# A change to a kernel

A Trainium2 kernel in raw Bass for eight cores. Each change is traced through the code before it is run; then its result is given, and at the end why.

## The inputs

From the reference program:

~~~python
D_MODEL = 1024
BATCH = 8
SEQ = 4096
DEPTH = 1
CHUNK = 64
SUB = 16
N_SUB = CHUNK // SUB
HG_DK = 128
HG_HEADS = D_MODEL // HG_DK
HG_DV = D_MODEL // HG_HEADS
HG_WIDTH = HG_HEADS * HG_DK
HG_VWIDTH = HG_HEADS * HG_DV
CONV_WIDTH = D_MODEL
CONV_TAPS = 31
FFN_HIDDEN = -(-8 * D_MODEL // (3 * 256)) * 256
DEEPNORM_ALPHA = (2 * DEPTH) ** 0.25
DEEPNORM_BETA = (8 * DEPTH) ** -0.25
LN_EPS = 1e-5
IN_WIDTH = 2 * HG_WIDTH + 2 * HG_VWIDTH + 2 * CONV_WIDTH + 2 * D_MODEL
IN_SPLITS = [HG_WIDTH,
             2 * HG_WIDTH,
             2 * HG_WIDTH + HG_VWIDTH,
             2 * HG_WIDTH + 2 * HG_VWIDTH,
             2 * HG_WIDTH + 2 * HG_VWIDTH + CONV_WIDTH,
             2 * HG_WIDTH + 2 * HG_VWIDTH + 2 * CONV_WIDTH,
             2 * HG_WIDTH + 2 * HG_VWIDTH + 2 * CONV_WIDTH + D_MODEL]
kernel_name = "hgrn2_conformer_conv_gated_hybrid"
def setup_inputs(seed: int = 0) -> dict:
    key = jax.random.key(seed)
    ks = jax.random.split(key, 20)
    f32 = jnp.float32
    def nrm(k, shape, scale):
        return jax.random.normal(k, shape, f32) * scale
    return {
        "x": jax.random.normal(ks[0], (BATCH, SEQ, D_MODEL), f32),
        "w_in": nrm(ks[1], (DEPTH, D_MODEL, IN_WIDTH), D_MODEL ** -0.5),
        "lb_param": nrm(ks[2], (DEPTH + 1, HG_WIDTH), 0.1),
        "hg_norm_g": 1.0 + nrm(ks[3], (DEPTH, HG_DV), 0.01),
        "w_hg_out": nrm(ks[4], (DEPTH, HG_VWIDTH, D_MODEL), HG_VWIDTH ** -0.5),
        "conv_w": nrm(ks[5], (DEPTH, CONV_TAPS, CONV_WIDTH), CONV_TAPS ** -0.5),
        "conv_b": nrm(ks[6], (DEPTH, CONV_WIDTH), 0.01),
        "conv_ln_g": 1.0 + nrm(ks[7], (DEPTH, CONV_WIDTH), 0.01),
        "conv_ln_b": nrm(ks[8], (DEPTH, CONV_WIDTH), 0.01),
        "w_conv_out": nrm(ks[9], (DEPTH, CONV_WIDTH, D_MODEL), CONV_WIDTH ** -0.5),
        "w_out": nrm(ks[10], (DEPTH, D_MODEL, D_MODEL), D_MODEL ** -0.5 * DEEPNORM_BETA),
        "ln1_g": 1.0 + nrm(ks[11], (DEPTH, D_MODEL), 0.01),
        "ln1_b": nrm(ks[12], (DEPTH, D_MODEL), 0.01),
        "w_ffn_in": nrm(ks[13], (DEPTH, D_MODEL, 2 * FFN_HIDDEN), D_MODEL ** -0.5),
        "w_ffn_out": nrm(ks[14], (DEPTH, FFN_HIDDEN, D_MODEL), FFN_HIDDEN ** -0.5 * DEEPNORM_BETA),
        "ln2_g": 1.0 + nrm(ks[15], (DEPTH, D_MODEL), 0.01),
        "ln2_b": nrm(ks[16], (DEPTH, D_MODEL), 0.01),
    }
~~~

## The kernel

This version passes the check below. Parts that the changes do not touch are left out, as marked.

~~~python
import numpy as np
from contextlib import ExitStack
import concourse.bass as bass
import concourse.mybir as mybir
from concourse.bass_utils import run_bass_kernel_spmd
F32 = mybir.dt.float32
BF16 = mybir.dt.bfloat16
AF = mybir.ActivationFunctionType
ALU = mybir.AluOpType
D = 1024
NH = 8
FFN = 2816
NJJ = FFN // 128
TAPS = 31
IN_W = 8192
ALPHA = 2.0 ** 0.25
LN_EPS = 1e-5
RMS_EPS = LN_EPS * 128.0
N_CORES = 8
SEQ = 4096
TS = 512
NST = SEQ // TS
GRAN = 256
ACT_SETS = {AF.Tanh: "A", AF.Silu: "A", AF.Ln: "B", AF.Exp: "B", AF.Sigmoid: "C"}
XLAT = 0.40
ACT_PEN = 2.6
ACT_HOLD = 0.0
DMA_RATE = 220000.0
class Prog:
    ENGS = ("pe", "act", "dve", "pool", "sp")
    SAME_SYNC = ("act", "dve", "pool")
    def __init__(self):
        self.ops = []
        self.lastw = {}
        self.readers = {}
        self.dsem_count = {}
        self.dsem_last = {}
        self.epoch = 0
    def add(self, eng, fn, reads=(), writes=(), dsem=None, dur=0.3, lat=0.0, tbl=None, nbytes=0, after=()):
        i = len(self.ops)
        deps = set(after)
        for r in reads:
            w = self.lastw.get(r)
            if w is not None:
                deps.add(w)
        for w_ in writes:
            lw = self.lastw.get(w_)
            if lw is not None:
                deps.add(lw)
            deps.update(self.readers.get(w_, ()))
        for r in reads:
            self.readers.setdefault(r, []).append(i)
        for w_ in writes:
            self.lastw[w_] = i
            self.readers[w_] = []
        deps.discard(i)
        op = dict(eng=eng, fn=fn, deps=deps, dsem=dsem, sig=False, dval=None, ep=self.epoch,
                  dur=dur, lat=lat, tbl=tbl, nbytes=nbytes)
        if dsem is not None:
            if dsem in self.dsem_last:
                deps.add(self.dsem_last[dsem])
            self.dsem_last[dsem] = i
            self.dsem_count[dsem] = self.dsem_count.get(dsem, 0) + 16
            op["dval"] = self.dsem_count[dsem]
        self.ops.append(op)
        return i
    def list_schedule(self):
        ops = self.ops
        n = len(ops)
        body = [i for i in range(n) if ops[i]["fn"] is not None]
        tailops = [i for i in range(n) if ops[i]["fn"] is None]
        succ = [[] for _ in range(n)]
        indeg = [0] * n
        for i in body:
            for d in ops[i]["deps"]:
                succ[d].append(i)
                indeg[i] += 1
        blev = [0.0] * n
        for i in reversed(body):
            m = 0.0
            for j in succ[i]:
                if blev[j] > m:
                    m = blev[j]
            op = ops[i]
            blev[i] = m + op["dur"] + op["lat"] + op["nbytes"] / DMA_RATE
        ready_t = [0.0] * n
        finish = [0.0] * n
        eng_free = {e: 0.0 for e in self.ENGS}
        dma_free = 0.0
        cur_tbl = None
        ready = {e: [] for e in self.ENGS}
        for i in body:
            if indeg[i] == 0:
                ready[ops[i]["eng"]].append(i)
        order = []
        left = len(body)
        while left:
            best = None
            for e in self.ENGS:
                lst = ready[e]
                if not lst:
                    continue
                if e == "act":
                    t_e = max(eng_free[e], min([ready_t[i] + (
                        ACT_HOLD if ops[i]["tbl"] not in (None, cur_tbl) else 0.0) for i in lst]))
                else:
                    t_e = max(eng_free[e], min([ready_t[i] for i in lst]))
                if best is None or t_e < best[0]:
                    best = (t_e, e)
            t_e, e = best
            lst = ready[e]
            cands = [i for i in lst if ready_t[i] <= t_e + 1e-9]
            if e == "act":
                now = [i for i in cands if ops[i]["tbl"] in (None, cur_tbl)]
                cands = now or cands
                i = max(cands, key=lambda q: (blev[q] - (ACT_PEN if (ops[q]["tbl"] not in (None, cur_tbl)) else 0.0), -q))
            else:
                i = max(cands, key=lambda q: (blev[q], -q))
            lst.remove(i)
            op = ops[i]
            dur = op["dur"]
            if e == "act" and op["tbl"] is not None and op["tbl"] != cur_tbl:
                dur += 1.3
                cur_tbl = op["tbl"]
            eng_free[e] = t_e + dur
            if op["dsem"] is not None:
                dma_free = max(dma_free, t_e + dur) + op["nbytes"] / DMA_RATE
                finish[i] = dma_free + op["lat"]
            else:
                finish[i] = t_e + dur + op["lat"]
            order.append(i)
            left -= 1
            for j in succ[i]:
                indeg[j] -= 1
                lat = 0.0 if ops[j]["eng"] == e and op["dsem"] is None else XLAT
                if finish[i] + lat > ready_t[j]:
                    ready_t[j] = finish[i] + lat
                if indeg[j] == 0:
                    ready[ops[j]["eng"]].append(j)
        order += tailops
        remap = {old: new for new, old in enumerate(order)}
        newops = [ops[i] for i in order]
        for op in newops:
            op["deps"] = {remap[d] for d in op["deps"]}
        self.ops = newops
        self.est_makespan = max(finish) if finish else 0.0
    def finalize(self):
        ops = self.ops
        for op in ops:
            keep = set()
            latest = {}
            for d in op["deps"]:
                dop = ops[d]
                if dop["dsem"] is not None:
                    keep.add(d)
                elif dop["eng"] != op["eng"] or op["eng"] in self.SAME_SYNC:
                    if d > latest.get(dop["eng"], -1):
                        latest[dop["eng"]] = d
            for d in latest.values():
                ops[d]["sig"] = True
                keep.add(d)
            op["deps"] = keep
        cnt = {}
        for op in ops:
            if op["dsem"] is None and op["sig"]:
                k = (op["eng"], op["ep"])
                cnt[k] = cnt.get(k, 0) + 1
                op["sval"] = cnt[k]
        self.max_sval = max(cnt.values()) if cnt else 0
        waited = {e: {} for e in self.ENGS}
        for op in ops:
            need = {}
            for d in op["deps"]:
                dop = ops[d]
                if dop["dsem"] is not None:
# ... lines 176 to 182 left out
            for key, val in need.items():
                if val > w.get(key, 0):
                    w[key] = val
                    waits.append((key, val))
            op["waits"] = waits
    def emit(self, block, esems, dsems):
        handles = {"pe": block.tensor, "act": block.scalar, "dve": block.vector,
                   "pool": block.gpsimd, "sp": block.sync}
        for ename in self.ENGS:
# ... lines 192 to 194 left out
            def body(eng, myops=myops, ename=ename):
                for op in myops:
                    for (kind, k), val in op["waits"]:
                        eng.wait_ge(dsems[k] if kind == "d" else esems[k], val)
                    if op["fn"] is None:
                        continue
                    inst = op["fn"](eng)
                    if op["dsem"] is not None:
                        inst.then_inc(dsems[op["dsem"]], 16)
                    elif op["sig"]:
                        inst.then_inc(esems[(ename, op["ep"])], 1)
            handles[ename](body)
class V:
    def __init__(self, ap, k):
        self.ap = ap
        self.k = k
    def r(self, pat, **kw):
        return V(self.ap.rearrange(pat, **kw), self.k)
    def bc(self, axis, shape):
        return V(self.ap.unsqueeze(axis).broadcast_to(shape), self.k)
class Tl:
    def __init__(self, nc, name, base, off, shape, dt):
        assert off % GRAN == 0
        self.esz = 4 if dt == F32 else 2
        n = 1
        for s in shape:
            n *= s
        self.bytes = n * self.esz
        self.off = off
        self.h = nc.alloc_sbuf_tensor_at("sb_" + name, [128] + list(shape), dt, offset=base + off)
        self.idx = np.arange(n).reshape(shape)
        self.cache = {}
    def __getitem__(self, sl):
        if not isinstance(sl, tuple):
            sl = (sl,)
        tag = str(sl)
        if tag not in self.cache:
            e = (self.off + self.idx[sl].ravel() * self.esz) // GRAN
            self.cache[tag] = [("m", int(g)) for g in np.unique(e)]
        return V(self.h[(slice(None),) + sl], self.cache[tag])
    def all(self):
        return self[tuple(slice(None) for _ in self.idx.shape)]
def fsz(ap):
    n = 1
    for d in ap.shape[1:]:
        n *= d
    return n
NPP = 64
NCST = 128 + 4 + TS
def build_nc():
    nc = bass.Bass("TRN2", target_bir_lowering=False)
    def din(name, shape):
        return nc.dram_tensor(name, shape, F32, kind="ExternalInput").ap()
    x_d = din("x", [SEQ, D])
    xt_d = din("xt", [NST, 128, 8 * TS])
    w1_d = din("w1", [NH, 6, 128, 1024])
    tp_d = din("tp", [8, 4, 128, 2048])
    wm_d = din("wm", [8, 128, 4 * 1024])
    wo_d = din("w_out", [D, D])
    f1_d = din("wf1", [NJJ, 128, 2048])
    f2_d = din("w_ffn_out", [FFN, D])
    pp_d = din("pp", [128, NPP])
    lnp_d = din("lnp", [128, 4, D])
    cst_d = din("cst", [128, NCST])
    out_d = nc.dram_tensor("out", [SEQ, D], F32, kind="ExternalOutput").ap()
    yD = nc.dram_tensor("yD", [8, 128, SEQ], F32, kind="Internal").ap()
    onD = nc.dram_tensor("onD", [128, NH, SEQ], BF16, kind="Internal").ap()
    mxD = nc.dram_tensor("mxD", [NST, 128, 8, TS], BF16, kind="Internal").ap()
    f1D = nc.dram_tensor("f1D", [NJJ, 128, 2048], BF16, kind="Internal").ap()
    P = Prog()
    es = ExitStack()
    with es:
        base = (nc.sbuf_base + 255) // 256 * 256
        room = nc.sbuf_usable_end - base
        K = 1024
        def tile(name, off, shape, dt):
            t = Tl(nc, name, base, int(off), shape, dt)
            assert t.off + t.bytes <= room, (name, t.off + t.bytes, room)
            return t
        class Bump:
            def __init__(self, at, end):
                self.at, self.end = int(at), int(end)
            def __call__(self, name, shape, dt):
                t = tile(name, self.at, shape, dt)
                self.at += (t.bytes + GRAN - 1) // GRAN * GRAN
                assert self.at <= self.end, (name, self.at, self.end)
                return t
        top = room // GRAN * GRAN
        c = Bump(0, 7 * K)
        identB = c("identB", [128], BF16)
        ones128 = c("ones128", [128], BF16)
        ones1024 = c("ones1024", [128], BF16)
        cst = c("cst", [NCST], F32)
        pp = c("pp", [NPP], F32)
        lbt = c("lbt", [4, NH], F32)
        st6 = [c(f"st{i}", [12], F32) for i in range(2)]
        mvs = [c(f"mv{i}", [2], F32) for i in range(2)]
        lgs = [c(f"lg{i}", [1], F32) for i in range(2)]
        rss = [c(f"rs{i}", [1], F32) for i in range(2)]
        mask = cst[0:128]
        e_rms = cst[128:129]
        e_ln = cst[129:130]
        e_ln4 = cst[130:131]
        scanmask = cst[132:132 + TS]
        xT = tile("xT", 7 * K, [NST, 8, TS], BF16)
        b = Bump(71 * K, top)
        NW = 10
        Wr = [b(f"W{i}", [8, 128], BF16) for i in range(NW)]
        Tp = [b(f"Tp{i}", [8, 2, 128], BF16) for i in range(4)]
        U2 = b("U2", [129, 32], BF16)
        Y2 = b("Y2", [32, 128], F32)
        YT = [b(f"YT{i}", [1024], F32) for i in range(4)]
        conv_end = b.at
        F = [[b(f"F{i}_{p}", [TS], F32) for i in range(4)] for p in range(2)]
# ... lines 309 to 324 left out
        NY = 11
# ... lines 326 to 332 left out
        un = [b2(f"un{i}", [8, TS], BF16) for i in range(2)]
        on = b2("on", [8, TS], BF16)
        wj = [tile(f"wj{i}", 71 * K + i * 8 * K, [4, 8, 128], BF16) for i in range(2)]
        b2 = Bump(conv_end, top)
        wj += [b2(f"wj{i}", [4, 8, 128], BF16) for i in range(2, 8)]
        mix = [b2(f"mix{i}", [TS], BF16) for i in range(4)]
        sab = [[b2(f"sab{i}_{q}", [TS], F32) for q in range(2)] for i in range(2)]
        wout = tile("wout", 7 * K, [8, D], BF16)
        wf2 = tile("wf2", 23 * K, [NJJ, D], BF16)
        lnt = tile("lnt", 71 * K, [4, D], F32)
        R = [tile(f"R{i}", Tp[0].off + i * 4 * K, [D], F32) for i in range(4)]
        mxi = [tile(f"mxi{i}", Tp[0].off + 16 * K + i * 8 * K, [8, TS], BF16) for i in range(2)]
        NF = 6
        f1r = [tile(f"f1r{i}", Tp[0].off + 32 * K + i * 4 * K, [2, 8, 128], BF16) for i in range(NF)]
        b3 = Bump(conv_end, top)
        actb = b3("actb", [NJJ, TS], BF16)
        hT = [b3(f"hT{i}", [8, TS], BF16) for i in range(2)]
        R += [b3(f"R{i}", [D], F32) for i in range(4, 8)]
        hb = [b3(f"hb{i}", [D], BF16) for i in range(2)]
        sg3 = [tile(f"sg{i}", 67 * K + i * 2 * K, [TS], F32) for i in range(2)]
        sg3 += [tile(f"sg{i}", 83 * K + i * 2 * K, [TS], F32) for i in range(2, 4)]
        psb = [es.enter_context(nc.psum_tensor(f"psb{i}", [128, 512], F32)) for i in range(8)]
        NEP = 8
        esems = {(e, ep): es.enter_context(nc.semaphore(f"s_{e}_{ep}"))
                 for e in ("pe", "act", "dve", "pool") for ep in range(NEP)}
        block = es.enter_context(nc.Block())
        def ks(*vs):
            out = []
            for v in vs:
                out += v.k
            return out
        def mm(out, lhsT, rhs, start, stop):
            o, l, r = out.ap, lhsT.ap, rhs.ap
            return P.add("pe", lambda e: e.matmul(o, lhsT=l, rhs=r, start=start, stop=stop), ks(lhsT, rhs), out.k,
                         dur=max(60, fsz(r)) / 2400.0 + 0.003, lat=0.15)
        def tr(out, in_):
            o, i, d = out.ap, in_.ap, identB.all().ap
            P.add("pe", lambda e: e.transpose(o, i, d), ks(in_, identB.all()), out.k, dur=0.06, lat=0.15)
        def act(out, in_, func, scale=None, bias=None):
            kw = {}
            rd = list(in_.k)
            ptr = 0
            for nm, v in (("scale", scale), ("bias", bias)):
                if v is None:
                    continue
                if isinstance(v, V):
                    kw[nm] = v.ap
                    rd += v.k
                    ptr += 1
                else:
                    kw[nm] = v
            o, i = out.ap, in_.ap
            return P.add("act", lambda e: e.activation(out=o, in_=i, func=func, **kw), rd, out.k,
                         dur=0.19 + fsz(o) / 1200.0 + 0.09 * ptr, tbl=ACT_SETS.get(func))
        def edur(eng, n, rate):
            return 0.16 + n / 960.0 / rate if eng == "dve" else 0.2 + n * 2.2 / 1200.0
        def tt(out, a, b_, op, eng="dve", rate=1.0):
            o, x, y = out.ap, a.ap, b_.ap
            return P.add(eng, lambda e: e.tensor_tensor(out=o, in0=x, in1=y, op=op), ks(a, b_), out.k,
                         dur=edur(eng, fsz(o), rate))
        def ts(out, a, s1, s2, op0, op1, eng="dve", rate=1.4):
            rd = list(a.k)
            sc = []
            for s in (s1, s2):
                if isinstance(s, V):
                    rd += s.k
                    sc.append(s.ap)
                else:
                    sc.append(s)
            o, x = out.ap, a.ap
            return P.add(eng, lambda e: e.tensor_scalar(out=o, in0=x, scalar1=sc[0], scalar2=sc[1], op0=op0, op1=op1),
                         rd, out.k, dur=(edur(eng, fsz(o), rate) if eng == "dve" else 0.2 + fsz(o) * 1.2 / 1200.0))
        def stt(out, a, s, b_, op0, op1, after=()):
            rd = ks(a, b_)
            if isinstance(s, V):
                rd += s.k
                sv = s.ap
            else:
                sv = s
            o, x, y = out.ap, a.ap, b_.ap
            return P.add("dve", lambda e: e.scalar_tensor_tensor(out=o, in0=x, scalar=sv, in1=y, op0=op0, op1=op1),
                         rd, out.k, dur=0.19 + fsz(o) / 960.0, after=after)
        def cp(out, in_, eng="dve", rate=1.0):
            if eng == "act":
                return act(out, in_, AF.Copy)
            o, i = out.ap, in_.ap
            return P.add(eng, lambda e: e.tensor_copy(out=o, in_=i), in_.k, out.k,
                         dur=(edur(eng, fsz(o), rate) if eng == "dve" else 0.2 + fsz(o) * 1.2 / 1200.0))
        def memset(out, val, eng="dve"):
            o = out.ap
            return P.add(eng, lambda e: e.memset(o, val), [], out.k, dur=0.1 + fsz(o) / 960.0)
        def vtr(out, in_):
            o, i = out.ap, in_.ap
            return P.add("dve", lambda e: e.transpose(out=o, in_=i), in_.k, out.k, dur=0.16 + fsz(o) / 960.0)
        dnames = []
        def dma(eng, out, in_, reads, writes, dsem, nbytes, after=()):
            if dsem not in dnames:
                dnames.append(dsem)
            return P.add(eng, lambda e: e.dma_start(out=out, in_=in_), reads, writes, dsem=dsem,
                         dur=(0.9 if eng == "pool" else 0.08), lat=2.0, nbytes=nbytes, after=after)
        def load(t, src, dsem, nbytes, cast=False, reads=(), after=()):
            return dma("pool" if cast else "sp", t.ap, src, list(reads), t.k, dsem, nbytes, after)
        ps_free = list(range(8))
        def newps():
            assert ps_free, "out of PSUM banks"
            i = ps_free.pop(0)
            return i
        def relps(*ids):
            for i in ids:
                assert i not in ps_free
                ps_free.append(i)
        def pv(i, a=0, z=512):
            return V(psb[i][:, a:z], [("ps", i)])
        def pv3(i, n):
            return V(psb[i][:].rearrange("p (a b) -> p a b", a=n), [("ps", i)])
        ctr = {}
        def ring(lst, name):
            i = ctr.get(name, 0)
            ctr[name] = i + 1
            return lst[i % len(lst)], i % len(lst)
        load(cst.all(), cst_d, "c0", 128 * NCST * 4)
        load(pp.all(), pp_d, "c1", 128 * NPP * 4)
        def wload(h, q):
            t, i = ring(Wr, "W")
            load(t.all(), w1_d[h, q].rearrange("p (k n) -> p k n", k=8), f"w{i}", 128 * 4096, cast=True)
            return t
        Wh = {}
        def xload(t, pieces):
            n = 8 // pieces
            for i in range(pieces):
                src = xt_d[t].rearrange("p (k n) -> p k n", k=8)[:, i * n:(i + 1) * n, :]
                load(xT[t, i * n:(i + 1) * n, :], src, f"x{t}_{i}", 128 * n * TS * 4, cast=True)
        Wh[("h", 0)] = [wload(0, 0)]
        xload(0, 4)
        Wh[("h", 0)] += [wload(0, q) for q in (1, 2, 3)]
        Wh[("g", 0)] = [wload(0, q) for q in (4, 5)]
        for t in range(1, NST):
            xload(t, 1)
        one = sgl[0]
        memset(one[0:128], 1.0 / 128.0)
        cp(ones128.all(), one[0:128])
        memset(one[128:256], 1.0 / 1024.0)
        cp(ones1024.all(), one[128:256])
        idf = sgl[1]
        memset(idf.all(), 0.0)
        memset(U2[0, :], 0.0)
        memset(Tb[0][0, :], 0.0)
        from_cst = V(cst.h[:, 0:128], cst[0:128].k)
        up = one[256:384]
        cp(up, from_cst)
        tt(idf[1:128], V(cst.h[:, 1:128], mask.k), V(cst.h[:, 0:127], mask.k), ALU.subtract)
        cp(idf[0:1], V(cst.h[:, 0:1], mask.k))
        cp(identB.all(), idf[0:128])
        lb0, lb1 = pp[0:8], pp[8:16]
        gn = pp[16:17]
        tt(lbt[3, :], lb0, lb1, ALU.subtract)
        act(lbt[0, :], lbt[3, :], AF.Sigmoid)
        ts(lbt[1, :], lbt[0, :], -0.5, 0.5, ALU.mult, ALU.add)
        ts(lbt[2, :], lbt[0, :], 0.5, -0.5, ALU.mult, ALU.add)
        ts(lbt[3, :], lbt[0, :], 0.5, 0.5, ALU.mult, ALU.add)
        def cbv(j):
            return pp[24 + j:25 + j]
        def cgv(j):
            return pp[32 + j:33 + j]
        def cbbv(j):
            return pp[40 + j:41 + j]
        last_pe = [0]
        def front(s):
            h, t = divmod(s, 8)
            p = s % 2
            if t == 0 and ("h", h) not in Wh:
                Wh[("h", h)] = [wload(h, q) for q in range(4)]
            wq, wf, wo, wi = Wh[("h", h)]
            F0, F1, F2, F3 = F[p]
            for (w, dst, fn) in ((wf, F1, AF.Tanh), (wq, F0, AF.Silu), (wo, og[p], AF.Silu)):
# ... lines 508 to 629 left out
        def conv(j):
# ... lines 631 to 641 left out
            for q4 in range(4):
# ... lines 643 to 646 left out
                yield
        def merged(gens):
            gens = list(gens)
            while gens:
                for g in list(gens):
                    try:
                        next(g)
                    except StopIteration:
                        gens.remove(g)
                        continue
                    yield
        def run(gens):
            for _ in merged(gens):
                pass
        def chain(*gens):
            for g in gens:
                yield from g
        def cast_f1(i, after):
            dma("pool", f1D[i], f1_d[i], [], [("f1D", i)], f"cf{i % 4}", 128 * 12288, after=[after])
        def lnconv(t):
# ... lines 667 to 694 left out
        def wmload(j):
            load(wj[j].all(), wm_d[j].rearrange("p (s k n) -> p s k n", s=4, k=8), f"wm{j}", 128 * 16384, cast=True)
        def onload(t):
            load(on.all(), onD[:, :, t * TS:(t + 1) * TS], "onl", 128 * 8192, reads=[("onD", t, h) for h in range(8)])
        def merge_tile(t):
# ... lines 700 to 719 left out
        P.epoch = 0
# ... lines 721 to 724 left out
        for s in range(64):
# ... lines 726 to 731 left out
            while gk < want:
                gg.append(glu(gk))
                gk += 1
                if gk % 8 == 0:
                    gg.append(conv(gk // 8 - 1))
            if gg:
                gens.append(chain(*gg))
            if s == 57:
                gens.append(lnconv(0))
            if s >= 8 and s % 2 == 0 and ncast < NJJ:
                cast_f1(ncast, last_pe[0])
                ncast += 1
            run(gens)
            if s == 62:
                wmload(0)
                wmload(1)
        while ncast < NJJ:
            cast_f1(ncast, last_pe[0])
            ncast += 1
        onload(0)
        for j in range(2, 8):
            wmload(j)
        for t in range(NST):
            P.epoch = 4 if t < 4 else 5
            gens = [merge_tile(t)]
            if t + 1 < NST:
                gens.append(lnconv(t + 1))
            if t == 2:
                load(wout.all(), wo_d.rearrange("(k p) n -> p k n", p=128), "wo", 128 * 32768, cast=True)
            if t >= 3:
                a, z = 4 * t - 12, 4 * t - 8
                load(wf2[a:z, :], f2_d[a * 128:z * 128, :].rearrange("(k p) n -> p k n", p=128), f"f2_{t}",
                     128 * 4096 * (z - a), cast=True)
            run(gens)
            if t + 1 < NST:
                onload(t + 1)
        load(lnt.all(), lnp_d, "lnt", 128 * 16384)
        load(wf2[20:22, :], f2_d[20 * 128:22 * 128, :].rearrange("(k p) n -> p k n", p=128), "f2_8", 128 * 8192, cast=True)
        f1q = []
        def f1load(t, jj):
            tl, i = ring(f1r, "f1r")
            load(tl.all(), f1D[jj].rearrange("p (s k n) -> p s k n", s=2, k=8), f"f1_{i}", 128 * 4096, reads=[("f1D", jj)])
            return tl
        def rload(t):
            for tb in range(4):
                i = (t % 2) * 4 + tb
                load(R[i].all(), x_d[t * TS + tb * 128:t * TS + tb * 128 + 128, :], f"r{i}", 128 * 4096)
        def mxload(t):
            load(mxi[t % 2].all(), mxD[t], f"mi{t % 2}", 128 * 8192, reads=[("mxD", t, j) for j in range(8)])
        def lnorm(r, gi, eps, hbt=None):
            q = ctr.get("ln", 0)
            ctr["ln"] = q + 1
            q %= 2
            s6, mv, lg, rs = st6[q], mvs[q], lgs[q], rss[q]
            for hf in range(2):
                o, i = s6[hf * 6:hf * 6 + 6], r[hf * 512:hf * 512 + 512]
                P.add("dve", lambda e, o=o.ap, i=i.ap: e.bn_stats(out=o, in_=i), i.k, o.k, dur=0.68)
            P.add("dve", lambda e, o=mv.all().ap, i=s6.all().ap: e.bn_aggr(out=o, in_=i), s6.all().k, mv.all().k, dur=0.2)
            act(lg.all(), mv[1:2], AF.Ln, bias=eps)
            act(rs.all(), lg.all(), AF.Exp, scale=-0.5)
            yield
            ts(r.all(), r.all(), mv[0:1], rs.all(), ALU.subtract, ALU.mult)
            tt(r.all(), r.all(), lnt[gi, :], ALU.mult)
            tt(r.all(), r.all(), lnt[gi + 1, :], ALU.add)
            if hbt is not None:
                cp(hbt.all(), r.all(), eng="act")
            yield
        def pre(t):
            rload(t)
            mxload(t)
            yield
            for tb in range(4):
                r = R[(t % 2) * 4 + tb]
                for hf in range(2):
                    ps = newps()
                    for kc in range(8):
                        mm(pv(ps), mxi[t % 2][kc, tb * 128:tb * 128 + 128], wout[kc, hf * 512:hf * 512 + 512],
                           kc == 0, kc == 7)
                    rv = r[hf * 512:hf * 512 + 512]
                    stt(rv, rv, 2.0 * ALPHA, pv(ps), ALU.mult, ALU.add)
                    relps(ps)
                    yield
                h_, _ = ring(hb, "hb")
                yield from lnorm(r, 0, e_ln4, h_)
                ps = newps()
                psv = V(psb[ps][:].bitcast(BF16), [("ps", ps)])
                for kc in range(8):
                    tr(V(psv.ap[:, kc * 128:kc * 128 + 128], psv.k), h_[kc * 128:kc * 128 + 128])
                cp(hT[t % 2][:, tb * 128:tb * 128 + 128], V(psv.ap.rearrange("p (a b) -> p a b", a=8), psv.k),
                   eng=("act" if tb % 2 else "dve"))
                relps(ps)
                yield
        def ffn1(t):
            for jj in range(NJJ):
                w = f1load(t, jj)
                pg, pu = newps(), newps()
                for (ps, si) in ((pg, 0), (pu, 1)):
                    for kc in range(8):
                        mm(pv(ps), w[si, kc, :], hT[t % 2][kc, :], kc == 0, kc == 7)
                sg, _ = ring(sg3, "sg3")
                act(sg.all(), pv(pg), AF.Silu)
                tt(actb[jj, :], sg.all(), pv(pu), ALU.mult)
                relps(pg, pu)
                yield
        def ffn2(t):
            for tb in range(4):
                i = (t % 2) * 4 + tb
                r = R[i]
                for hf in range(2):
                    ps = newps()
                    for kc in range(NJJ):
                        mm(pv(ps), actb[kc, tb * 128:tb * 128 + 128], wf2[kc, hf * 512:hf * 512 + 512],
                           kc == 0, kc == NJJ - 1)
                        if kc % 8 == 7:
                            yield
                    rv = r[hf * 512:hf * 512 + 512]
                    stt(rv, rv, ALPHA, pv(ps), ALU.mult, ALU.add)
                    relps(ps)
                    yield
                yield from lnorm(r, 2, e_ln)
                row = t * TS + tb * 128
                dma("sp", out_d[row:row + 128, :], r.all().ap, r.all().k, [], f"o{i}", 128 * 4096)
        P.epoch = 6
        run([pre(0)])
        for t in range(NST):
            P.epoch = 6 if t < 4 else 7
            gens = [chain(ffn1(t), ffn2(t))]
            if t + 1 < NST:
                gens.append(pre(t + 1))
            run(gens)
        dsems = {d: es.enter_context(nc.semaphore("d_" + d)) for d in dnames}
        P.add("sp", None)
        fin = P.ops[-1]
        P.list_schedule()
        P.finalize()
        print("list schedule: estimated makespan %.0f us, %d ops, max count %d, %d dma semaphores" % (
            P.est_makespan, len(P.ops), P.max_sval, len(dnames)))
        fin["waits"] = [(("d", f"o{i}"), P.dsem_count[f"o{i}"]) for i in range(8)]
        P.emit(block, esems, dsems)
    return nc
def make_consts():
    cst = np.zeros((128, NCST), np.float32)
    p = np.arange(128)[:, None]
    t = np.arange(128)[None, :]
    cst[:, 0:128] = (p <= t).astype(np.float32)
    cst[:, 128] = RMS_EPS
    cst[:, 129] = LN_EPS
    cst[:, 130] = 4.0 * LN_EPS
    m = np.zeros(TS, np.float32)
    m[::64] = 1.0
    cst[:, 132:132 + TS] = m
    return cst
def pack_params(lb_param, hg_norm_g, conv_b, conv_ln_g, conv_ln_b):
    pp = np.zeros((128, NPP), np.float32)
    pp[:, 0:16] = lb_param.reshape(2, NH, 128).transpose(2, 0, 1).reshape(128, 16)
    pp[:, 16] = hg_norm_g.reshape(128)
    pp[:, 24:32] = conv_b.reshape(8, 128).T
    pp[:, 32:40] = conv_ln_g.reshape(8, 128).T
    pp[:, 40:48] = conv_ln_b.reshape(8, 128).T
    return pp
def toeplitz(conv_w):
    m = np.zeros((1024, 2, 32, 32), np.float32)
    for r in range(32):
        for q in range(32):
# ... lines 896 to 899 left out
    m = m.reshape(8, 4, 32, 2, 32, 32)
    out = np.zeros((8, 4, 32, 32, 2, 4, 32), np.float32)
    for g in range(4):
        out[:, g, :, :, :, g, :] = m[:, g].transpose(0, 3, 1, 2, 4)
    out = out.reshape(8, 128, 4, 8 * 2 * 128).transpose(0, 2, 1, 3)
    return np.ascontiguousarray(out)
def blocks(w):
    n = w.shape[1] // 128
    return np.ascontiguousarray(w.reshape(8, 128, n, 128).transpose(2, 1, 0, 3)).reshape(n, 128, 1024)
def make_in_maps(x, w_in, lb_param, hg_norm_g, w_hg_out, conv_w, conv_b, conv_ln_g, conv_ln_b,
                 w_conv_out, w_out, ln1_g, ln1_b, w_ffn_in, w_ffn_out, ln2_g, ln2_b):
    f = lambda a: np.ascontiguousarray(np.asarray(a, dtype=np.float32))
    lnp = np.ascontiguousarray(np.broadcast_to(
        np.stack([f(ln1_g)[0], f(ln1_b)[0], f(ln2_g)[0], f(ln2_b)[0]])[None], (128, 4, D)))
    wb = blocks(f(w_in)[0]).reshape(8, 8, 128, 1024)
    w1 = np.ascontiguousarray(np.stack([wb[0], wb[1], wb[3], wb[2], wb[4], wb[5]], axis=1))
    w1 = w1[:, [0, 1, 2, 3, 4, 5]]
    wm = np.stack([wb[6], wb[7], blocks(f(w_conv_out)[0]), blocks(f(w_hg_out)[0])], axis=2)
# ... lines 918 to 930 left out
        maps.append(dict(shared, x=xs[i], xt=np.ascontiguousarray(xt).reshape(NST, 128, 8 * TS)))
    return maps
def kernel(**inputs):
    in_maps = make_in_maps(**inputs)
    nc = build_nc()
    res = run_bass_kernel_spmd(nc, in_maps, core_ids=list(range(N_CORES)))
    return np.stack([np.asarray(r["out"], dtype=np.float32) for r in res.results], axis=0)
~~~

## The check

Each version is built for the chip and then run in the instruction-level simulator with its race detector on. The run must end, and the outputs must be finite and agree with the reference within bounds. A version can fail by a data race, a semaphore race, a deadlock, NaN or inf, wrong values, a read of memory that it has not written, or a refusal by the build. The simulator fills memory that was never written with NaN and refuses most reads of bytes that still belong to an earlier tile. The race detector takes semaphore waits and drains, with what follows from them, as order. Queue order serves between TensorE's matmuls and transposes, except in the row-tile case below; on another engine it does not order a compute instruction's write after an earlier compute instruction's read, whatever the distance. It also counts as data races, when nothing orders them, two engines on one PSUM bank and 32-partition quadrant, reads included; two matmuls from different row tiles of one tiling mode into one bank and quadrant; and two Pool instructions in which different Q7 cores both read or both write the same 16 partitions, the cores being counted from each operand's start partition. A wait on an engine's compute instruction covers its earlier compute instructions. Most reads of SBUF or PSUM bytes last written under another tensor's name are refused, padding included.

## Change 1, to the kernel above

~~~diff
--- before.py
+++ after.py
@@ -36,7 +36,7 @@
         self.dsem_count = {}
         self.dsem_last = {}
         self.epoch = 0
-    def add(self, eng, fn, reads=(), writes=(), dsem=None, dur=0.3, lat=0.0, tbl=None, nbytes=0, after=()):
+    def add(self, eng, fn, reads=(), writes=(), dsem=None, dur=0.3, lat=0.0, tbl=None, nbytes=0, after=(), behind=()):
         i = len(self.ops)
         deps = set(after)
         for r in reads:
@@ -54,7 +54,7 @@
             self.lastw[w_] = i
             self.readers[w_] = []
         deps.discard(i)
-        op = dict(eng=eng, fn=fn, deps=deps, dsem=dsem, sig=False, dval=None, ep=self.epoch,
+        op = dict(eng=eng, fn=fn, behind=set(behind), deps=deps, dsem=dsem, sig=False, dval=None, ep=self.epoch,
                   dur=dur, lat=lat, tbl=tbl, nbytes=nbytes)
         if dsem is not None:
             if dsem in self.dsem_last:
@@ -72,7 +72,7 @@
         succ = [[] for _ in range(n)]
         indeg = [0] * n
         for i in body:
-            for d in ops[i]["deps"]:
+            for d in ops[i]["deps"] | ops[i]["behind"]:
                 succ[d].append(i)
                 indeg[i] += 1
         blev = [0.0] * n
@@ -240,7 +240,7 @@
         n *= d
     return n
 NPP = 64
-NCST = 128 + 4 + TS
+NCST = 128 + 4
 def build_nc():
     nc = bass.Bass("TRN2", target_bir_lowering=False)
     def din(name, shape):
@@ -287,6 +287,7 @@
         cst = c("cst", [NCST], F32)
         pp = c("pp", [NPP], F32)
         lbt = c("lbt", [4, NH], F32)
+        scm = c("scm", [TS], F32)
         st6 = [c(f"st{i}", [12], F32) for i in range(2)]
         mvs = [c(f"mv{i}", [2], F32) for i in range(2)]
         lgs = [c(f"lg{i}", [1], F32) for i in range(2)]
@@ -295,7 +296,6 @@
         e_rms = cst[128:129]
         e_ln = cst[129:130]
         e_ln4 = cst[130:131]
-        scanmask = cst[132:132 + TS]
         xT = tile("xT", 7 * K, [NST, 8, TS], BF16)
         b = Bump(71 * K, top)
         NW = 10
@@ -348,9 +348,9 @@
         actb = b3("actb", [NJJ, TS], BF16)
         hT = [b3(f"hT{i}", [8, TS], BF16) for i in range(2)]
         R += [b3(f"R{i}", [D], F32) for i in range(4, 8)]
-        hb = [b3(f"hb{i}", [D], BF16) for i in range(2)]
+        hb = [tile(f"hb{i}", 87 * K + i * 2 * K, [D], BF16) for i in range(2)]
         sg3 = [tile(f"sg{i}", 67 * K + i * 2 * K, [TS], F32) for i in range(2)]
-        sg3 += [tile(f"sg{i}", 83 * K + i * 2 * K, [TS], F32) for i in range(2, 4)]
+        sg3 += [b3(f"sg{i}", [TS], F32) for i in range(2, 4)]
         psb = [es.enter_context(nc.psum_tensor(f"psb{i}", [128, 512], F32)) for i in range(8)]
         NEP = 8
         esems = {(e, ep): es.enter_context(nc.semaphore(f"s_{e}_{ep}"))
@@ -361,10 +361,10 @@
             for v in vs:
                 out += v.k
             return out
-        def mm(out, lhsT, rhs, start, stop):
+        def mm(out, lhsT, rhs, start, stop, behind=()):
             o, l, r = out.ap, lhsT.ap, rhs.ap
             return P.add("pe", lambda e: e.matmul(o, lhsT=l, rhs=r, start=start, stop=stop), ks(lhsT, rhs), out.k,
-                         dur=max(60, fsz(r)) / 2400.0 + 0.003, lat=0.15)
+                         dur=max(60, fsz(r)) / 2400.0 + 0.003, lat=0.15, behind=behind)
         def tr(out, in_):
             o, i, d = out.ap, in_.ap, identB.all().ap
             P.add("pe", lambda e: e.transpose(o, i, d), ks(in_, identB.all()), out.k, dur=0.06, lat=0.15)
@@ -425,11 +425,18 @@
             o, i = out.ap, in_.ap
             return P.add("dve", lambda e: e.transpose(out=o, in_=i), in_.k, out.k, dur=0.16 + fsz(o) / 960.0)
         dnames = []
+        row = {}
         def dma(eng, out, in_, reads, writes, dsem, nbytes, after=()):
             if dsem not in dnames:
                 dnames.append(dsem)
+            if row:
+                i = dma_add(eng, out, in_, reads, writes, dsem, nbytes, after, [row[eng]] if eng in row else [])
+                row[eng] = i
+                return i
+            return dma_add(eng, out, in_, reads, writes, dsem, nbytes, after, [])
+        def dma_add(eng, out, in_, reads, writes, dsem, nbytes, after, behind):
             return P.add(eng, lambda e: e.dma_start(out=out, in_=in_), reads, writes, dsem=dsem,
-                         dur=(0.9 if eng == "pool" else 0.08), lat=2.0, nbytes=nbytes, after=after)
+                         dur=(0.9 if eng == "pool" else 0.08), lat=2.0, nbytes=nbytes, after=after, behind=behind)
         def load(t, src, dsem, nbytes, cast=False, reads=(), after=()):
             return dma("pool" if cast else "sp", t.ap, src, list(reads), t.k, dsem, nbytes, after)
         ps_free = list(range(8))
@@ -450,8 +457,6 @@
             i = ctr.get(name, 0)
             ctr[name] = i + 1
             return lst[i % len(lst)], i % len(lst)
-        load(cst.all(), cst_d, "c0", 128 * NCST * 4)
-        load(pp.all(), pp_d, "c1", 128 * NPP * 4)
         def wload(h, q):
             t, i = ring(Wr, "W")
             load(t.all(), w1_d[h, q].rearrange("p (k n) -> p k n", k=8), f"w{i}", 128 * 4096, cast=True)
@@ -462,12 +467,22 @@
             for i in range(pieces):
                 src = xt_d[t].rearrange("p (k n) -> p k n", k=8)[:, i * n:(i + 1) * n, :]
                 load(xT[t, i * n:(i + 1) * n, :], src, f"x{t}_{i}", 128 * n * TS * 4, cast=True)
-        Wh[("h", 0)] = [wload(0, 0)]
+        row["none"] = 0
+        wf0, _ = ring(Wr, "W")
+        load(YT[0].all(), w1_d[0, 1], "yt0", 128 * 4096)
+        load(pp.all(), pp_d, "c1", 128 * NPP * 4)
+        load(cst.all(), cst_d, "c0", 128 * NCST * 4)
         xload(0, 4)
-        Wh[("h", 0)] += [wload(0, q) for q in (1, 2, 3)]
-        Wh[("g", 0)] = [wload(0, q) for q in (4, 5)]
+        wq0, wo0, wi0 = [wload(0, q) for q in (0, 2, 3)]
+        Wh[("h", 0)] = [wq0, wf0, wo0, wi0]
+        Wh[("g", 0)] = [wload(0, q) for q in (5, 4)][::-1]
         for t in range(1, NST):
             xload(t, 1)
+        row.clear()
+        cp(wf0.all().r("p k n -> p (k n)"), YT[0].all(), rate=1.6)
+        memset(scm.all(), 0.0)
+        memset(V(scm.h[:, 0:TS:64], scm.all().k), 1.0)
+        scanmask = scm.all()
         one = sgl[0]
         memset(one[0:128], 1.0 / 128.0)
         cp(ones128.all(), one[0:128])
@@ -762,9 +777,10 @@
                 a, z = 4 * t - 12, 4 * t - 8
                 load(wf2[a:z, :], f2_d[a * 128:z * 128, :].rearrange("(k p) n -> p k n", p=128), f"f2_{t}",
                      128 * 4096 * (z - a), cast=True)
+            if t == NST - 1:
+                break
             run(gens)
-            if t + 1 < NST:
-                onload(t + 1)
+            onload(t + 1)
         load(lnt.all(), lnp_d, "lnt", 128 * 16384)
         load(wf2[20:22, :], f2_d[20 * 128:22 * 128, :].rearrange("(k p) n -> p k n", p=128), "f2_8", 128 * 8192, cast=True)
         f1q = []
@@ -796,6 +812,8 @@
             if hbt is not None:
                 cp(hbt.all(), r.all(), eng="act")
             yield
+        last_pre = [0]
+        last_ffn = [0]
         def pre(t):
             rload(t)
             mxload(t)
@@ -805,8 +823,9 @@
                 for hf in range(2):
                     ps = newps()
                     for kc in range(8):
-                        mm(pv(ps), mxi[t % 2][kc, tb * 128:tb * 128 + 128], wout[kc, hf * 512:hf * 512 + 512],
-                           kc == 0, kc == 7)
+                        last_pre[0] = mm(pv(ps), mxi[t % 2][kc, tb * 128:tb * 128 + 128],
+                                         wout[kc, hf * 512:hf * 512 + 512], kc == 0, kc == 7,
+                                         [last_pre[0]] if kc == 0 and last_pre[0] and t == 0 else [])
                     rv = r[hf * 512:hf * 512 + 512]
                     stt(rv, rv, 2.0 * ALPHA, pv(ps), ALU.mult, ALU.add)
                     relps(ps)
@@ -840,8 +859,9 @@
                 for hf in range(2):
                     ps = newps()
                     for kc in range(NJJ):
-                        mm(pv(ps), actb[kc, tb * 128:tb * 128 + 128], wf2[kc, hf * 512:hf * 512 + 512],
-                           kc == 0, kc == NJJ - 1)
+                        last_ffn[0] = mm(pv(ps), actb[kc, tb * 128:tb * 128 + 128], wf2[kc, hf * 512:hf * 512 + 512],
+                                         kc == 0, kc == NJJ - 1,
+                                         [last_ffn[0]] if kc == 0 and last_ffn[0] and t == NST - 1 else [])
                         if kc % 8 == 7:
                             yield
                     rv = r[hf * 512:hf * 512 + 512]
@@ -851,8 +871,12 @@
                 yield from lnorm(r, 2, e_ln)
                 row = t * TS + tb * 128
                 dma("sp", out_d[row:row + 128, :], r.all().ap, r.all().k, [], f"o{i}", 128 * 4096)
+        def late(n, g):
+            for _ in range(n):
+                yield
+            yield from g
+        run(gens + [late(13, pre(0))])
         P.epoch = 6
-        run([pre(0)])
         for t in range(NST):
             P.epoch = 6 if t < 4 else 7
             gens = [chain(ffn1(t), ffn2(t))]
@@ -877,9 +901,6 @@
     cst[:, 128] = RMS_EPS
     cst[:, 129] = LN_EPS
     cst[:, 130] = 4.0 * LN_EPS
-    m = np.zeros(TS, np.float32)
-    m[::64] = 1.0
-    cst[:, 132:132 + TS] = m
     return cst
 def pack_params(lb_param, hg_norm_g, conv_b, conv_ln_g, conv_ln_b):
     pp = np.zeros((128, NPP), np.float32)
~~~

### Trace

1. Hunks in order.
 - `add`: new `behind`, stored on the op.
 - `list_schedule`: successors from `deps | behind`.
 - `NCST` 644 to 132; the input `cst` shrinks.
 - New tile `scm` [512] F32 in the constants; `scanmask` no longer a slice of `cst`.
 - `hb` moves to 87K and 89K; `sg3[2:4]` moves into `b3`.
 - `mm` takes `behind`.
 - `row`/`dma_add` chain DMAs per issuing engine.
 - Opening loads reordered; the block (0, 1) goes through `YT[0]` and a VectorE copy into `wf0`.
 - Memsets build `scm`.
 - At t = 7 the merge loop breaks before `run(gens)`.
 - `pre` and `ffn2` matmuls get `behind`.
 - `run(gens + [late(13, pre(0))])` replaces `run([pre(0)])`, before `P.epoch = 6`.
 - The host mask is removed.

2. Could `behind` make a cycle? Every entry is an index returned by an earlier `P.add`, so edges point backward. `succ` and `indeg` use the same union, so a pair in both sets is counted once. `blev` walks the body in reverse, which still respects the edges. The set is not remapped afterwards, but the printed code reads it only before the remap. It produces no semaphore wait, and the data dependencies stay in `deps`. No deadlock comes from here.

3. Constants space, rounded to 256: three bf16 tiles 768, `cst` 528 to 768, `pp` 256, `lbt` 256, `scm` 2048, then st, mv, lg, rs 8 x 256 = 2048. The sum is 6144, under 7168.

4. `scm`: is every byte written under that name before it is read? `memset(scm.all(), 0.0)` writes 512 columns; the second memset writes columns 0, 64, ..., 448 with keys of the whole tile. That is a write after a write on VectorE, and `SAME_SYNC` holds "dve", so a wait is kept. The removed host mask had ones at the same columns. The values agree.

5. Opening loads: `ring(Wr, "W")` gives W0 to `wf0`, then q = 0, 2, 3 get W1 to W3, and 5, 4 get W4, W5. The list `[wq0, wf0, wo0, wi0]` matches `wq, wf, wo, wi`. The reversed list is [block 4, block 5], as before. `YT[0]` is [1024] F32, 4 KiB per partition, matching `w1_d[0, 1]` of [128, 1024]. The copy reads `YT[0]` after its DMA semaphore and casts to bf16 in SBUF, which is legal on VectorE. The first tracked reader of W0 waits for the copy through `lastw`. Later reuse of W0 by `wload` is ordered by the granules.

6. Third-phase addresses. `Wr` is 71K to 91K, `Tp` 91K to 107K, `U2` 8448 bytes, `Y2` 16K, `YT` 16K, so `conv_end` = 147.25K. `lnt` is 4 x 1024 x 4 = 16K, at 71K to 87K. The old `sg3[2]` was at 83K + 2 x 2K = 87K, so it did not overlap `lnt`; `hb` now takes that 87K to 91K, and `sg3[2:4]` takes the 4K that `hb` leaves in `b3`. `b3` ends where it ended before.

7. Second-phase addresses: `wj[0]` is at 71K to 79K and `wj[1]` at 79K to 87K, each 4 x 8 x 128 x 2 = 8 KiB. `wj[2..7]` run from 147.25K. So `lnt` covers exactly `wj[0]` and `wj[1]`. `xT[t]` is 8 KiB at 7K + 8K·t, so `xT[7]` is 63K to 71K. `wf2[20:22]` is at 23K + 40K = 63K to 67K, inside `xT[7]`.

8. The merge loop by hand.
 - t = 0: gens = [merge_tile(0), lnconv(1)], run, `onload(1)`.
 - t = 4: `wf2[4:8]` goes to 31K to 39K, which is `xT[3]`, already consumed; run; `onload(5)`.
 - t = 7: gens = [merge_tile(7)]; `wf2[16:20]` goes to 55K to 63K, which is `xT[6]`; then `break`.
 - `merged` advances each entry by `next(g)`, so the entry is a generator, and creating it does not execute its body. At the break no instruction of merge_tile(7) has been added by a run.

9. What is added next? The unchanged lines follow the loop directly: `load(lnt.all(), lnp_d, "lnt", 128 * 16384)` and `load(wf2[20:22, :], ...)`. Only after the definitions comes `run(gens + [late(13, pre(0))])`. So in `P.ops` the `lnt` load precedes all instructions of merge_tile(7).

10. Does the dependency tracker repair this? `add` takes order from the order of calls. The `lnt` load writes granules 71K to 87K, so it depends on the earlier readers of `wj[0]` and `wj[1]`, that is merges 0 to 6. A matmul of merge 7 that reads `wj[0]` finds `lastw` equal to the `lnt` load and waits for it. The scheduler cannot move the matmul ahead, since it is a true dependency in `deps`. On every schedule the matmul reads bytes that `lnt` wrote.

11. Does merge 7 really read `wj[0]`? `merge_tile` is left out. What is printed: `wmload` fills each `wj[j]` once, for j = 0 to 7, before the loop over t, with the four weight blocks of output block j. Nothing reloads them, and `mxload` requires `("mxD", t, j)` for every j in 0 to 7. Output block 0 of tile 7 therefore needs `wj[0]`, and its gates need `xT[7]`, whose lower half `wf2[20:22]` has replaced. The old code ran merge 7 before both loads, so there the loads waited for its reads. That order is now inverted.

12. How does it show? `wj0` and `lnt` are separate tensors from `alloc_sbuf_tensor_at` under different names. A read through `wj0` of bytes last written through `lnt` is refused by the check, before the values matter. The same holds for `xT` under `wf2`. It is no data race: the semaphore waits order the accesses, in the wrong sense.

13. Remaining places. `pre(0)` takes one bank at a time with no yield while it is held; the banks merge 7 holds cannot be counted from the printed lines. `R[0..3]` and `mxi[0]` at 91K to 115K could meet `un` or `on`, whose offsets are left out. `mxload(0)` reads `mxD[0]`, written by merge 0. The epoch of `pre(0)` is now 5; waits are keyed by engine and epoch and the engine counts follow schedule order, so that closes on the printed lines.

14. Forecast: the constants, the reordered loads and `behind` hold. The certain fault on every schedule is that the `lnt` and `wf2[20:22]` loads overwrite `wj[0]`, `wj[1]` and half of `xT[7]` before merge_tile(7) reads them, so the run should stop at a read of bytes that hold another tile's data. Wrong values rank second, a bank assertion in the build third.

Verdict before the run: it reads memory that it has not written, or goes out of bounds (chance of passing: 4 in 100).

### Result

The version read memory that it had not written, or went out of bounds.

~~~text
RuntimeError: Attempt to read data for sbuf tensor sb_wj0_142 (id: 105) accessed memory that's potentially conflicting with
  - sb_lnt_160 (line 224, 
~~~

## Trying a fix

Steps 9 to 12 name this fault: `sb_wj0_142`, id 105, is read at bytes held by `sb_lnt_160`, whose entry carries line 224 before the message is cut. Both late loads must follow merge 7; the `lnt` reads and `hT` writes of `pre(0)` must follow too.

~~~diff
--- before.py
+++ after.py
@@ -782,6 +782,10 @@
             run(gens)
             onload(t + 1)
-        load(lnt.all(), lnp_d, "lnt", 128 * 16384)
-        load(wf2[20:22, :], f2_d[20 * 128:22 * 128, :].rearrange("(k p) n -> p k n", p=128), "f2_8", 128 * 8192, cast=True)
+        merge_done = [0]
+        def tail(g):
+            yield from g
+            load(lnt.all(), lnp_d, "lnt", 128 * 16384)
+            load(wf2[20:22, :], f2_d[20 * 128:22 * 128, :].rearrange("(k p) n -> p k n", p=128), "f2_8", 128 * 8192, cast=True)
+            merge_done[0] = 1
         f1q = []
         def f1load(t, jj):
@@ -830,4 +834,6 @@
                     stt(rv, rv, 2.0 * ALPHA, pv(ps), ALU.mult, ALU.add)
                     relps(ps)
+                    yield
+                while not merge_done[0]:
                     yield
                 h_, _ = ring(hb, "hb")
@@ -876,5 +882,5 @@
                 yield
             yield from g
-        run(gens + [late(13, pre(0))])
+        run([tail(g) for g in gens] + [late(13, pre(0))])
         P.epoch = 6
         for t in range(NST):
~~~

`tail` adds both loads after the last instruction of merge 7, so the tracker makes them wait for its reads. `merge_done` keeps `lnorm` and the `hT[0]` writes, which overlap `wj4` and `wj5`, behind that point, while the first matmuls of `pre(0)` may still interleave. `pre` holds no bank at a yield. The remaining risk is `R[0..3]` or `mxi[0]` meeting `un` or `on`, whose offsets are left out; they likely lie higher. Chance of passing: 84 in 100.

The patched version passed the check.

The run confirms the order: no refusal returns (not run on a chip). The patch cures the fault. "Both late loads must follow merge 7" is wider than needed: `lnt` has only to follow the reads of `wj[0]` and `wj[1]`, and `wf2[20:22]` those of the lower half of `xT[7]`. The `lnt` reads have only to follow their load, and the `hT[0]` writes the reads of `wj[4]` and `wj[5]`. Given up is the call-order overlap of `lnorm` and later steps with merge 7. "They likely lie higher" was a guess at left-out lines; the pass shows no conflict, not the offsets. No hunk was tested alone.

## Why change 1 failed

The deciding rule is the check's: most reads of bytes last written under another tensor's name are refused, as this read of `wj[0]` was. `Prog.add` takes dependencies from call order, so a load added before the deferred body, into bytes that the body reads, precedes those reads on every schedule. In the kernel before change 1, `run(gens)` at t = 7 came before both loads, which protected those reads.

A chip would compute wrong values: the printed dependency makes merge 7's matmuls on `wj[0]` wait for the load and then multiply by LayerNorm parameters (not run).

The trace in hindsight. The forecast was right, by the real cause. Steps 8 to 10 decided it, and they hold. Step 11 inferred merge 7's read of `wj[0]` from printed lines, since `merge_tile` is left out; the message confirms it. Step 12's second overwrite, `wf2[20:22]` over `xT[7]`, was not run to a message; the patched version lacks it, because that load now follows merge 7.

Step 13 left out one meeting: `hT[0]`, 169.25K to 177.25K, lies over `wj[4]` and `wj[5]`. Whether `pre(0)` would have written it too early rests on the left-out rounds of `merge_tile`; the patched version holds it back. Step 13's doubt about running out of PSUM banks is settled by the failing run: the refusal came at a read in the simulator, so the build had finished without tripping the assertion in `newps`. Its doubt about `un`/`on` is not settled by that run; the patched version still starts `rload(0)` and `mxload(0)` after 13 rounds and passed.

To carry over. When a body is deferred as an unrun generator and dependencies come from call order, check every write added before its reads against the buffers that those reads still need.
